# A change to a kernel

A Trainium2 kernel in Tile. Each change is traced through the code before it is run; then its result is given, and at the end why.

## The inputs

From the reference program:

~~~python
D_MODEL = 1024
BATCH = 1
SEQ = 256
DEPTH = 2
CHUNK = 64
N_A = DEPTH // 2
N_B = DEPTH - N_A
N_DENSE = (DEPTH + 1) // 2
N_MOE = DEPTH // 2
GMLP_CHUNK = 128
A_FFN = 6 * D_MODEL
A_HALF = A_FFN // 2
A_GROUPS = 8
A_GROUP_DIM = A_HALF // A_GROUPS
B_HEAD_DIM = 64
B_HEADS = D_MODEL // B_HEAD_DIM
Q_BLOCK = 128
D_FF = ((8 * D_MODEL // 3 + 255) // 256) * 256
N_EXPERTS = 8
TOP_K = 2
D_EXPERT = 7 * D_MODEL // 2
RMS_EPS = 1e-6
NEG_INF = -1e30
HEAD_DIM = 64
ROT_DIM = HEAD_DIM // 4
ROPE_THETA = 500000.0
DIL_GROUPS = ((128, 1), (512, 4), (2048, 16))
HEADS_PER_DIL_GROUP = 2
N_HEADS_A = len(DIL_GROUPS) * HEADS_PER_DIL_GROUP
N_HEADS_B = 6
N_HEADS_M = 4
MOBA_BLOCK = 256
MOBA_TOPK = 3
MOBA_Q_CHUNK = 32
N_MEM = 256
D_FF_2 = 4 * D_MODEL
N_BRANCH = 3
WIDTH_A = N_HEADS_A * HEAD_DIM
WIDTH_A_OUT = HEADS_PER_DIL_GROUP * HEAD_DIM
WIDTH_B = N_HEADS_B * HEAD_DIM
WIDTH_M = N_HEADS_M * HEAD_DIM
D_IN = 3 * WIDTH_A + 3 * WIDTH_B + WIDTH_M + N_BRANCH * D_MODEL
def setup_inputs(seed=0):
    out = dict(first_inputs(seed))
    for name, value in second_inputs(seed + 1).items():
        if name != "x":
            out[name + "_2"] = value
    return out
def setup_inputs(seed=0):
    import zlib
    import numpy as np
    out = dict(_drawn_inputs(seed))
    spreads = {}
    factors = {'a_v_norm_g': 3.173,
     'kv_norm_g': 8.0,
     'kv_b_f': 3.658,
     'k_norm_g': 3.925,
     'b_norm_g': 4.478,
     'q_norm_g': 8.0,
     'norm_mix_2': 3.945,
     'norm_mem_2': 8.0}
    for name, (base, spread) in spreads.items():
        noise = np.random.default_rng([zlib.crc32(name.encode()), seed]).standard_normal(out[name].shape)
        drawn = base * np.exp(spread * noise) if base else spread * noise
        out[name] = jnp.asarray(drawn.astype(out[name].dtype))
    for name, factor in factors.items():
        out[name] = (out[name] * factor).astype(out[name].dtype)
    return out
~~~

## The kernel

This version passes the check below. Parts that the changes do not touch are left out, as marked.

~~~python
from contextlib import ExitStack
import numpy as np
import concourse.bass as bass
import concourse.tile as tile
from concourse import mybir
from concourse._compat import with_exitstack
F32 = mybir.dt.float32
F32R = mybir.dt.float32r
I32 = mybir.dt.int32
U32 = mybir.dt.uint32
AF = mybir.ActivationFunctionType
OP = mybir.AluOpType
P = 128
S = 256
NT = 2
# ... lines 16 to 28 left out
def f32(ap):
    return ap.bitcast(F32)
# ... lines 31 to 35 left out
        self.raw, self.hl, self.rest, self.gains = {}, {}, [], {}
# ... lines 37 to 44 left out
        t = self.raw_pool.tile([P, 2048], F32, name="wraw")
        for c in self.halves(nk * n) if i == 0 else [slice(0, nk * n)]:
            self.nc.sync.dma_start(t[:, c], src[:, c])
        self.raw[i] = t
# ... lines 49 to 124 left out
PAIRS = [(7, 0), (6, 1), (5, 2), (4, 3)]
# ... lines 126 to 249 left out
def tile_two_blocks(ctx: ExitStack, tc: tile.TileContext, a, out):
    nc = tc.nc
    V, A, T, G = nc.vector, nc.scalar, nc.tensor, nc.gpsimd
    X_AXIS = mybir.AxisListType.X
    const = ctx.enter_context(tc.tile_pool(name="const", bufs=1))
    rawp = ctx.enter_context(tc.tile_pool(name="raw", bufs=RAW_BUFS))
# ... lines 256 to 273 left out
        at, o = {}, 0
# ... lines 275 to 308 left out
    V.tensor_scalar(ident, jp, 0.0, None, op0=OP.is_equal)
# ... lines 310 to 314 left out
    T.transpose(bank[7][:, :ng], gstack[:ng, :], ident[:ng, :ng])
    V.tensor_copy(gall[:, :ng], bank[7][:, :ng])
    def more_consts():
        V.tensor_scalar(trs[:, 0, :], jp, 0.0, -1.0, op0=OP.is_lt, op1=OP.mult)
        V.tensor_scalar(trs[:, 1, :], jp, 0.0, None, op0=OP.is_ge)
        V.memset(cmask[:, 0, :], 0.0)
        V.tensor_scalar(cmask[:, 1, :], jp, 0.0, NEG, op0=OP.is_gt, op1=OP.mult)
# ... lines 322 to 326 left out
    dn = bank[4:8]
# ... lines 328 to 331 left out
    def rsqrt(dst, src, n, scale, E):
# ... lines 333 to 335 left out
        E.tensor_scalar(z, src, 0.5 * scale, 0.5 * EPS, op0=OP.mult, op1=OP.add)
        E.tensor_scalar(y.bitcast(I32), z.bitcast(I32), -0.5, float(0x5F3759DF - 0x400000 - (1 << 31)),
                        op0=OP.mult, op1=OP.add)
        for it in range(3):
            o = dst if it == 2 else y
            if n == 1:
                E.tensor_scalar(q, y, y, z, op0=OP.mult, op1=OP.mult)
                E.tensor_scalar(o, q, -1.5, y, op0=OP.add, op1=OP.mult)
            else:
                E.tensor_mul(q, y, y)
                E.tensor_mul(q, q, z)
                E.tensor_scalar(q, q, -1.5, None, op0=OP.add)
                E.tensor_mul(o, y, q)
    def hidden_rstd(t, E=G):
# ... lines 350 to 352 left out
        E.tensor_scalar(halfr[:, t:t + 1], rstd[:, t:t + 1], 0.5, None, op0=OP.mult)
    def rs(t):
        return rstd[:, t:t + 1]
    def half(n):
        return slice(512 * n, 512 * n + 512)
    def sumsq(t, n):
        A.activation(scr, h[:, t, half(n)], AF.Square, accum_out=ss[:, t, n:n + 1])
    def table(func):
        A.activation(warm, gall[:, 0:1], func)
    fills, later, timed = [], [], []
    def after(n, f):
        timed.append([n, f])
    def pump():
# ... lines 366 to 370 left out
        if fills:
            fills.pop(0)()
        elif later:
            later.pop(0)()
    def flush():
        while fills:
            fills.pop(0)()
    def mm3(o, xh, xl, wh, wl, first, last):
        n = len(xh)
        for i in range(n):
            T.matmul(o, xh[i], wh[i], start=first and i == 0, stop=False)
            T.matmul(o, xl[i], wh[i], start=False, stop=False)
        for i in range(n):
            T.matmul(o, xh[i], wl[i], start=False, stop=last and i == n - 1)
# ... lines 385 to 405 left out
    def narrow(key, n, X, evac, zT, b):
# ... lines 407 to 410 left out
        A.activation(zT, b[:n, :S], AF.Copy)
        def back():
            b = tr_ring.next()
            for t in range(NT):
                T.transpose(b[:, n * t:n * t + n], zT[:, P * t:P * t + P], ident[:n, :n])
# ... lines 416 to 418 left out
    def accumulate(t, n, tiles, first, last):
        mm3(dn[2 * t + n], [x[t][0][:, k, :] for x, k, _, _ in tiles], [x[t][1][:, k, :] for x, k, _, _ in tiles],
            [w[0][:, j, half(n)] for _, _, w, j in tiles], [w[1][:, j, half(n)] for _, _, w, j in tiles], first, last)
# ... lines 422 to 424 left out
        tiles = [(x, k, ws[i // 2], i % 2) for i, (x, k) in enumerate(xk)]
# ... lines 426 to 432 left out
    def part_T(src, n, dh, dl, g=None, b=None, scale=1.0):
        b = b or tr_ring.next()
        for k in range(n):
            T.transpose(b[:, P * k:P * k + P], src(k), ident)
        bv = b[:, :P * n].rearrange("p (k t) -> p k t", t=P)
        if g is not None:
            xf = small.tile([P, n, P], F32, name="xf")
            V.tensor_mul(xf, bv, g[:, :, None].to_broadcast([P, n, P]))
            A.activation(dh, xf, AF.Copy)
            V.tensor_sub(dl, xf, f32(dh))
        elif scale != 1.0:
            A.activation(dh, bv, AF.Copy, scale=scale)
            V.scalar_tensor_tensor(dl, bv, scale, f32(dh), op0=OP.mult, op1=OP.subtract)
        else:
            A.activation(dh, bv, AF.Copy)
# ... lines 448 to 450 left out
    def half_T(X, t, n, src, g=None, b=None, scale=1.0):
        part_T(lambda k: src[:, 512 * n + P * k:512 * n + P * k + P], 4,
               X[t][0][:, 4 * n:4 * n + 4, :], X[t][1][:, 4 * n:4 * n + 4, :],
               None if g is None else g[:, 4 * n:4 * n + 4], b, scale)
    def add_h(t, n):
        V.tensor_add(h[:, t, half(n)], h[:, t, half(n)], dn[2 * t + n])
        sumsq(t, n)
    def turn(X, g, more=None):
        def fin(t, n):
# ... lines 460 to 468 left out
            if (t, n) == (1, 1):
                half_T(X, 1, 0, h[:, 1, :], g)
                fills.insert(0, lambda: half_T(X, 1, 1, h[:, 1, :], g))
# ... lines 472 to 481 left out
    for _ in range(16):
        T.transpose(bank[3][:, :P], ident, ident)
    fills += [lambda t=t: half_T(X, t, 1, h[:, t, :], gcol("a"), bank[6 + t]) for t in range(NT)]
    W.slow = 1
    with ExitStack() as ph:
# ... lines 487 to 493 left out
        def spatial_T(q):
            b = tr_ring.next()
            for i in range(4):
                T.transpose(b[:, P * i:P * i + P], wsp[:, 4 * q + i, :], ident)
# ... lines 498 to 500 left out
        def v_out(c):
            def evac(t, ps):
                gv = pa.tile([P, 512], F32, name="gv", bufs=2)
                A.activation(gv, ps, AF.Gelu, scale=rs(t))
                A.activation(scr, gv, AF.Square, accum_out=vss[:, t, c:c + 1])
                V.tensor_mul(vg[t][:, half(c)], gv, gvb[:, half(c)])
            return evac
        for c in range(6):
            if c in (4, 5):
                fills.append(lambda c=c: spatial_T(c - 4))
            if c == 3:
                fills.append(more_consts)
# ... lines 513 to 515 left out
        V.tensor_reduce(rvs, vss, axis=X_AXIS, op=OP.add)
        rsqrt(rv, rvs, NT, 1.0 / A_HALF, V)
        wsps = [pa.tile([P, 8, P], F32, name=f"wsps{t}", tag=f"wsp{t}") for t in range(NT)]
        for t in range(NT):
            V.tensor_scalar(wsps[t], wspT, rv[:, t:t + 1], None, op0=OP.mult)
        us, vs, prod, pT = {}, {}, {}, {}
        bias_s = gcol("s")
        def spatial(g, t):
            b = tr_ring.next()
            T.matmul(b[:, :GRP], wsps[t][:, g, :], vg[t][:, GRP * g:GRP * g + GRP], start=True, stop=True)
            vs[g, t] = pa.tile([P, GRP], F32, name=f"vs{t}", bufs=2)
            A.activation(vs[g, t], b[:, :GRP], AF.Identity, bias=bias_s[:, g:g + 1])
        def u_out(g):
            def evac(t, ps):
                us[g, t] = pa.tile([P, GRP], F32, name="u", tag="gv", bufs=2)
                A.activation(us[g, t], ps, AF.Gelu, scale=rs(t))
# ... lines 532 to 534 left out
        def gate_u(g, t):
            prod[g, t] = pa.tile([P, GRP], F32, name=f"prod{t}", bufs=2)
            V.tensor_mul(prod[g, t], us.pop((g, t)), vs.pop((g, t)))
        def prod_T(g, t):
            if t == 0:
                pT[g] = [tuple(pa.tile([P, 3, P], F32R, name=f"pT{q}{i}", bufs=2) for q in "hl") for i in range(NT)]
            pr = prod.pop((g, t))
# ... lines 542 to 545 left out
        for g in range(8):
            for t in range(NT):
                if g:
                    fills.append(lambda g=g, t=t: (prod_T(g - 1, t), spatial(g, t)))
            up(("au", g), GRP, X, u_out(g))
            flush()
# ... lines 552 to 560 left out
        prod_T(7, 1)
        X = new_xt()
        down([("ao", 10), ("ao", 11)], [out_k(k) for k in range(20, 24)], False, True, turn(X, gcol("f")))
    W.gains["mkv"] = lambda l, b: gcol(f"mem{l}")[:, 4 * b:4 * b + 4]
    XM = {}
    def memory_T(t, n):
        mem = memkv[:, t, half(n)].rearrange("p (k t) -> p k t", t=P)
        A.activation(scr, mem.rearrange("p k t -> p (k t)"), AF.Square, accum_out=mss[:, t, n:n + 1])
        part_T(lambda k: mem[:, k, :], 4, XM[t][0][:, 4 * n:4 * n + 4, :], XM[t][1][:, 4 * n:4 * n + 4, :])
        if n:
# ... lines 571 to 577 stand in the diff
            A.activation(vm[l][:, t, :], ps[:, S:], AF.Copy, scale=rmem[:, t:t + 1])
            def keys_T():
                b = banks.pop(0) if banks else tr_ring.next()
                for k in range(2):
                    T.transpose(b[:, P * k:P * k + P], km[:, P * k:P * k + P], ident)
# ... lines 583 to 589 stand in the diff
        sa, prods, pT = {}, {}, {}
        def a_out(c):
            def evac(t, ps):
                w = FF_COLS[c][1]
                sa[t] = pf.tile([P, 512], F32, name=f"sa{t}")
                A.activation(sa[t][:, :w], ps, AF.Silu, scale=rs(t))
            return evac
        def b_out(c):
            def evac(t, ps):
                w = FF_COLS[c][1]
                prods[c, t] = pf.tile([P, 512], F32, name=f"prod{t}")
                V.scalar_tensor_tensor(prods[c, t][:, :w], ps, rs(t), sa[t][:, :w], op0=OP.mult, op1=OP.mult)
            return evac
        def prod_T(c, t):
# ... lines 604 to 606 left out
            pr = prods.pop((c, t))
            part_T(lambda k: pr[:, P * k:P * k + P], nk, pT[c][t][0][:, :nk, :], pT[c][t][1][:, :nk, :])
        def f_down(b, **kw):
            down([("fo", b)], [(pT[b // 2], 2 * (b % 2) + i) for i in range(2)], b == 0)
        for c, (c0, w) in enumerate(FF_COLS):
            up(("fa", c), w, X, a_out(c))
            if c:
                for t in range(NT):
                    fills.append(lambda c=c, t=t: prod_T(c - 1, t))
            up(("fb", c), w, X, b_out(c))
            flush()
# ... lines 618 to 626 left out
    with ExitStack() as ph:
# ... lines 628 to 641 left out
        def heads_out(q, c):
            def evac(t, ps):
                if c == 0 and t == 0:
                    raws[q] = pb.tile([P, NT, 16, 64], F32, name=q + "raw", tag="raw")
                rr = raws[q][:, t, 8 * c:8 * c + 8, :].rearrange("p h d -> p (h d)")
                A.activation(rr, ps, AF.Copy, scale=rs(t))
                sq = gate[:, t, half(c)]
                A.activation(sq, rr, AF.Square)
                V.tensor_reduce(hss[:, t, 8 * c:8 * c + 8], sq.rearrange("p (h d) -> p h d", d=64),
                                axis=X_AXIS, op=OP.add)
# ... lines 652 to 659 left out
        def heads_T(q, g):
            hT[q, g] = pb.tile([65, 2, S], F32, name=q + "T", bufs=2)
            b = tr_ring.next()
            for i in range(2):
                for t in range(NT):
                    c = S * i + P * t
                    T.transpose(b[:65, c:c + P], aug[q][:, t, 2 * g + i, :], ident)
            A.activation(hT[q, g].rearrange("p h t -> p (h t)"), b[:65], AF.Copy, scale=gqk if q == "k" else 1.0)
        for t, n in TN:
            fills.append(lambda t=t, n=n: half_T(XB, t, n, h[:, t, :], gcol("b")))
# ... lines 670 to 672 left out
        def f_out(t, ps):
            V.scalar_tensor_tensor(z[:, t, :], ps, rs(t), bfb, op0=OP.mult, op1=OP.add)
        f_back = narrow(("f",), 16, X, f_out, pb.tile([16, S], F32, name="fzT", tag="sc", bufs=2), up_ring.next())
        fe, fu, fm, fl = (pb.tile([P, NT, 16], F32, name=n) for n in ("fe", "fu", "fm", "fl"))
        def log_sigmoid():
            f_back()
            A.activation(fe, z, AF.Abs)
            A.activation(fe, fe, AF.Exp, scale=-1.0)
            V.tensor_scalar(fu, fe, 1.0, None, op0=OP.add)
# ... lines 682 to 684 left out
            V.scalar_tensor_tensor(gqk[:64], gq[:64, 0:1], 0.125, gq[:64, 1:2], op0=OP.mult, op1=OP.mult)
            V.tensor_scalar(fm, fu, -1.0, None, op0=OP.add)
# ... lines 687 to 691 left out
            V.tensor_scalar(fm, z, -1.0, 0.0, op0=OP.mult, op1=OP.max)
            V.tensor_add(fl, fl, fm)
        ls = log_sigmoid()
        fills += [lambda: next(ls, None)] * 3
        aug["k"] = heads_norm("k")
        def decay():
            b = tr_ring.next()
            for t in range(NT):
                T.matmul(b[:, 16 * t:16 * t + 16], trs[:, t, :], fl[:, t, :], start=True, stop=True)
            for t in range(NT):
                V.tensor_copy(aug["k"][:, t, :, 64:65], b[:, 16 * t:16 * t + 16].rearrange("p (h o) -> p h o", o=1))
        def v_heads(c):
            def evac(t, ps):
                A.activation(vv[:, t, 8 * c:8 * c + 8, :], ps.rearrange("p (h d) -> p h d", d=64), AF.Copy, scale=rs(t))
            return evac
        up(("q", 0), 512, XB, heads_out("q", 0))
        fills.append(decay)
# ... lines 709 to 711 left out
        fills.append(lambda: heads_T("k", 0))
        up(("v", 0), 512, X, v_heads(0))
        fills.append(lambda: heads_T("q", 0))
        up(("v", 1), 512, X, v_heads(1))
        flush()
        def gate_out(c):
            def evac(t, ps):
                A.activation(gate[:, t, half(c)], ps, AF.Tanh, scale=halfr[:, t:t + 1])
# ... lines 720 to 723 left out
        gs = gate_steps()
        s_ring, o_bank = Ring(dn[0:2]), dn[2]
# ... lines 726 to 729 left out
        def scores(hd):
            b = s_ring.next()
            g, i = divmod(hd, 2)
            for t in range(NT):
                T.matmul(b[:, P * t:P * t + P * (t + 1)], hT["q", g][:, i, P * t:P * t + P],
# ... lines 735 to 738 left out
            for t in range(NT):
                V.tensor_tensor_reduce(s[:, sl[t]], b[:, sl[t]], cmask[:, 1 - t:2, :].rearrange("p a b -> p (a b)"),
                                       -1.0, 3.0e38, OP.add, OP.min, nm[:, t:t + 1])
            for t in range(NT):
                A.activation(s[:, sl[t]], s[:, sl[t]], AF.Exp, scale=-1.0, bias=nm[:, t:t + 1],
                             accum_out=den[:, t, hd:hd + 1])
            sb[hd] = s
        def probs_T(hd):
            b = tr_ring.next()
            s = sb.pop(hd)
            for i in range(3):
                T.transpose(b[:, P * i:P * i + P], s[:, P * i:P * i + P], ident)
            pts[hd] = pb.tile([P, 3, P], F32, name="pt", bufs=2)
            V.tensor_copy(pts[hd], b[:, :3 * P].rearrange("p (k t) -> p k t", t=P))
        def values(hd):
            b = o_bank.rearrange("p (t h d) -> p t h d", t=NT, d=64)
            pt = pts.pop(hd)
            T.matmul(b[:, 0, hd % 4, :], pt[:, 0, :], vv[:, 0, hd, :], start=True, stop=True)
            for i in range(2):
                T.matmul(b[:, 1, hd % 4, :], pt[:, 1 + i, :], vv[:, i, hd, :], start=i == 0, stop=i == 1)
# ... lines 759 to 764 left out
        def gated(g):
            sl = slice(256 * g, 256 * g + 256)
            V.scalar_tensor_tensor(ob[:, :, sl], gate[:, :, sl], 1.0, ob[:, :, sl], op0=OP.add, op1=OP.mult)
        def gated_T(g):
            b = tr_ring.next()
            for t in range(NT):
                for k in range(2):
                    T.transpose(b[:, 256 * t + P * k:256 * t + P * k + P],
                                ob[:, t, 256 * g + P * k:256 * g + P * k + P], ident)
            for t in range(NT):
                bv = b[:, 256 * t:256 * t + 256].rearrange("p (k t) -> p k t", t=P)
                dh, dl = (X[t][q][:, 2 * g:2 * g + 2, :] for q in range(2))
                A.activation(dh, bv, AF.Copy, scale=0.5)
                V.scalar_tensor_tensor(dl, bv, 0.5, f32(dh), op0=OP.mult, op1=OP.subtract)
        scores(0)
        for hd in range(16):
# ... lines 781 to 785 left out
            if hd == 0 or hd % 2 and hd < 15:
                next(gs, None)
# ... lines 788 to 794 left out
        for _ in gs:
# ... lines 796 to 802 left out
        fills.append(lambda: gated_T(3))
# ... lines 804 to 813 left out
    with ExitStack() as ph:
        px = ph.enter_context(tc.tile_pool(name="route", bufs=1))
        ph2 = ph.enter_context(ExitStack())
        pm = ph2.enter_context(tc.tile_pool(name="moe", bufs=2))
        gmb = [pm.tile([P, 512], F32, name="gmb", tag="pTs") for _ in range(2)]
        g_row = row_bcast(a["m_norm_g"], D)
        for n in range(2):
            nc.gpsimd.dma_start(gmb[n], g_row[:, half(n)])
        XN = [[pm.tile([P, KD, P], F32R, name="xn", tag=tag, bufs=b) for tag, b in tags]
# ... lines 823 to 829 left out
        V.tensor_scalar(tie, iota8, 7.0, 1.0e6, op0=OP.is_equal, op1=OP.mult)
        V.tensor_add(tie, tie, iota8)
        before = pm.tile([P, P], F32R, name="before", tag="sas", bufs=1)
        V.tensor_scalar(before, jp, 0.0, None, op0=OP.is_gt)
        ones = pm.tile([P, P], F32R, name="ones", tag="msa", bufs=1)
        V.tensor_scalar(ones, jp, 0.0, 1.0, op0=OP.mult, op1=OP.add)
        gate = px.tile([P, NT, 8], F32, name="mgate")
        slot = px.tile([P, NT, 8], F32, name="slot")
        gate_r = px.tile([P, NT, 8], F32, name="gate_r")
# ... lines 839 to 843 left out
        prod2 = pm.tile([P, 512], F32, name="prods", bufs=1)
        G.memset(prod2[64:P, :], 0.0)
        xts = {}
        def gained(t, n):
            xts[t, n] = pm.tile([P, 512], F32, name="xnt", tag="mpTl" if t else "mpTh")
            G.tensor_mul(xts[t, n], h[:, t, half(n)], gmb[n])
        fills.append(lambda: None)
        fills.extend(lambda t=t, n=n: memory_T(t, n) for t, n in TN)
        down([("bo", 2), ("bo", 3)], [(X, k) for k in range(4, 8)], False, True, turn(XN, gcol("m"), gained))
        W.slow = 2
        mkv = up_steps(("mkv", 0), 512, XM, up_ring, memory_out(0, pm, name="km", tag="msa", bufs=1))
        next(mkv)
        def normed_hi(t, n):
            A.activation(xn[0][:, t, half(n)], xts[t, n], AF.Copy, scale=rs(t))
        def normed(t, n):
            V.scalar_tensor_tensor(xn[1][:, t, half(n)], xts[t, n], rs(t), f32(xn[0][:, t, half(n)]),
                                   op0=OP.mult, op1=OP.subtract)
        flush()
        lg = pm.tile([P, NT, 8], F32, name="lg", bufs=1)
        def route_out(t, ps):
            V.tensor_scalar(lg[:, t, :], ps, rs(t), None, op0=OP.mult)
        r_back = narrow(("r",), 8, XN, route_out, pm.tile([8, S], F32, name="rzT", tag="ohT"), dn[0])
        mx = pm.tile([P, NT, 8], F32, name="mx", bufs=1)
        mi = pm.tile([P, NT, 8], U32, name="mi", bufs=1)
        mif = pm.tile([P, NT, 8], F32, name="mif", bufs=1)
        g2 = pm.tile([P, NT, 2], F32, name="g2", bufs=1)
        hot2 = pm.tile([P, NT, 2, 8], F32, name="hot2", bufs=1)
        msk = pm.tile([P, NT, 8], F32R, name="msk", bufs=1)
# ... lines 872 to 883 left out
        def positions():
            b = tr_ring.next()
            T.matmul(b[:, 0:8], before, msk[:, 0, :], start=True, stop=True)
            T.matmul(b[:, 8:16], ones, msk[:, 0, :], start=True, stop=False)
            T.matmul(b[:, 8:16], before, msk[:, 1, :], start=False, stop=True)
            T.matmul(b[:, 16:24], ones, msk[:, 0, :], start=True, stop=False)
            T.matmul(b[:, 16:24], ones, msk[:, 1, :], start=False, stop=True)
            V.scalar_tensor_tensor(slot, b[:, 0:16].rearrange("p (t e) -> p t e", t=NT), 1.0, f32(msk),
                                   op0=OP.add, op1=OP.mult)
            return b[:, 16:24]
        def by_rank(count):
            key = pm.tile([P, 8], F32, name="rkey", bufs=1)
            cmp = pm.tile([P, 8, 8], F32, name="rcmp", bufs=1)
            sel = pm.tile([P, 8, 8], F32, name="rsel", bufs=1)
            rank = pm.tile([P, 8], F32, name="rank", bufs=1)
            idf = pm.tile([P, 8], F32, name="idf", bufs=1)
            V.scalar_tensor_tensor(key, count, 8.0, tie, op0=OP.mult, op1=OP.add)
            V.tensor_tensor(cmp, key[:, None, :].to_broadcast([P, 8, 8]), key[:, :, None].to_broadcast([P, 8, 8]),
                            op=OP.is_lt)
            V.tensor_reduce(rank, cmp, axis=X_AXIS, op=OP.add)
# ... lines 904 to 906 left out
            V.tensor_reduce(idf, cmp, axis=X_AXIS, op=OP.add)
            V.tensor_copy(ids, idf[0:1, :])
            V.tensor_scalar(base, rank, 4.0, -64.0, op0=OP.is_lt, op1=OP.mult)
            V.tensor_scalar(base, base, 128.0, None, op0=OP.add)
            V.tensor_sub(key, count, base)
            V.tensor_reduce(idf[:, 0:1], key, axis=X_AXIS, op=OP.max)
            V.tensor_scalar(nmax, idf[0:1, 0:1], 128.0, None, op0=OP.add)
            return sel
        def ranked_cols(dst, src, sel):
            for t in range(NT):
                c = pm.tile([P, 8, 8], F32, name="rcmp", bufs=1)
                V.tensor_mul(c, sel, src[:, t, None, :].to_broadcast([P, 8, 8]))
                V.tensor_reduce(dst[:, t, :], c, axis=X_AXIS, op=OP.add)
        def gates():
            V.tensor_scalar(g2[:, :, 0:1], g2[:, :, 1:2], 1.0, None, op0=OP.add)
            V.reciprocal(g2[:, :, 0:1], g2[:, :, 0:1])
            for t in range(NT):
                V.scalar_tensor_tensor(gate[:, t, :], hot2[:, t, 1, :], g2[:, t, 1:2], hot2[:, t, 0, :],
                                       op0=OP.mult, op1=OP.add)
                V.tensor_scalar(gate[:, t, :], gate[:, t, :], g2[:, t, 0:1], None, op0=OP.mult)
        free = list(bank[2:4])
        def pair_hot(p):
            l, s_ = PAIRS[p]
            r = pair[p] = {}
            r["oh"] = pm.tile([P, NT, 2 * P], F32R, name="oh", bufs=1)
            for t in range(NT):
                V.tensor_scalar(r["oh"][:, t, 0:P], iota1, slot_r[:, t, l:l + 1], None, op0=OP.is_equal)
                V.tensor_scalar(r["oh"][:, t, P:].rearrange("p (a b) -> p a b", b=64),
                                iota1[:, None, 0:64].to_broadcast([P, 2, 64]), slot_r[:, t, s_:s_ + 1], None,
                                op0=OP.is_equal)
        def pair_turn(p):
            l, s_ = PAIRS[p]
            r = pair[p]
            r["ohT"] = pm.tile([P, 2, NT, P], F32R, name="ohT")
            b = free.pop(0)
            for q in range(2):
                for t in range(NT):
# ... lines 944 to 959 stand in the diff
                r["xl"] = tuple(pm.tile([P, KD, P], F32R, name=f"xg{i}", bufs=1) for i in "hl")
                r["xs"] = pm.tile([P, KD, P], F32R, name="xgs")
            b = free.pop(0)
            for k in range(2):
                f0 = P * (2 * j + k)
                for t in range(NT):
                    T.matmul(b[:, 192 * k:192 * k + 192], xn[q][:, t, f0:f0 + P], r["oh"][:, t, 0:192],
                             start=t == 0, stop=t == NT - 1)
            bv = b[:, :384].rearrange("p (k c) -> p k c", c=192)
            A.activation(r["xl"][q][:, 2 * j:2 * j + 2, :], bv[:, :, 0:P], AF.Copy)
            A.activation(r["xs"][:, 2 * j:2 * j + 2, 64 * q:64 * q + 64], bv[:, :, P:], AF.Copy)
            free.append(b)
        def pair_scatter(p, i, t, n):
            r = pair[p]
# ... lines 974 to 980 stand in the diff
            def g():
                if not done:
# ... lines 983 to 995 stand in the diff
            def a_out(ps):
                sa[0] = pm.tile([P, 512], F32, name="sa", tag="msa", bufs=1)
                A.activation(sa[0], ps, AF.Silu)
            def b_out(ps, c):
                pr = pm.tile([P, 512], F32, name="prod", tag="mprod", bufs=1)
                V.tensor_mul(pr, ps, sa[0])
                def turn_():
                    b = free.pop(0)
                    for k in range(4):
                        T.transpose(b[:, P * k:P * k + P], pr[:, P * k:P * k + P], ident)
                    bv = b.rearrange("p (k t) -> p k t", t=P)
                    if c in WHOLE:
                        pT[c] = pm.tile([P, 4, P], F32, name="pTw", tag="mpTh")
                        A.activation(pT[c], bv, AF.Copy)
                    else:
                        pT[c] = tuple(pm.tile([P, 4, P], F32R, name=f"pT{q}", tag=f"mpT{q}") for q in "hl")
                        A.activation(pT[c][0], bv, AF.Copy)
                        V.tensor_sub(pT[c][1], bv, f32(pT[c][0]))
                    free.append(b)
                turned[c] = once(turn_)
                after(4, turned[c])
            def out(k):
                c = k // 2
                if c in WHOLE:
                    w = cur[0].take(("mo", e, k))
                    for n in range(2):
                        for i in range(2):
                            T.matmul(dn[n], pT[c][:, 2 * (k % 2) + i, :], w[:, i, half(n)], start=False, stop=False)
                else:
                    wh, wl = cur[0].take(("mo", e, k))
                    ks = [2 * (k % 2) + i for i in range(2)]
                    for n in range(2):
                        mm3(dn[n], [pT[c][0][:, j, :] for j in ks], [pT[c][1][:, j, :] for j in ks],
# ... lines 1029 to 1035 stand in the diff
                    for nm in ("ma", "mb"):
                        ps = free.pop(0)
                        for i in range(2):
                            wh, wl = cur[0].take((nm, e, c, i))
                            ks = range(4 * i, 4 * i + 4)
                            mm3(ps, [xh[:, k, :] for k in ks], [xl[:, k, :] for k in ks],
                                [wh[:, k, :] for k in range(4)], [wl[:, k, :] for k in range(4)], i == 0, i == 1)
                            if i:
                                a_out(ps) if nm == "ma" else b_out(ps, c)
                                free.append(ps)
# ... lines 1046 to 1051 left out
        def small_steps(p):
            e = PAIRS[p][1]
            sa, pT, turned = {}, {}, {}
            def mm2(o, x, wh, wl, first, last):
                n = len(x)
                for j, w in enumerate((wh, wl)):
                    for i in range(n):
                        T.matmul(o, x[i], w[i], start=first and i + j == 0, stop=last and j == 1 and i == n - 1)
            def a_out(ps):
                s_ = sa[0] = pm.tile([64, 512], F32, name="sas", bufs=1)
                A.activation(s_, ps[64:P, :], AF.Copy)
                V.tensor_add(s_, ps[0:64, :], s_)
                sa[1] = once(lambda: A.activation(s_, s_, AF.Silu))
                after(2, sa[1])
            def b_out(ps, c):
                pr = prod2
                sa[1]()
                A.activation(pr[0:64, :], ps[64:P, :], AF.Copy)
                V.tensor_add(pr[0:64, :], ps[0:64, :], pr[0:64, :])
                V.tensor_mul(pr[0:64, :], pr[0:64, :], sa[0])
                def turn_():
                    b = free.pop(0)
                    for k in range(4):
                        T.transpose(b[:, P * k:P * k + P], pr[:, P * k:P * k + P], ident)
                    bv = b.rearrange("p (k t) -> p k t", t=P)[:, :, 0:64]
                    pT[c] = pm.tile([P, 4, P], F32R, name="pTs")
                    A.activation(pT[c][:, :, 0:64], bv, AF.Copy)
                    V.tensor_sub(pT[c][:, :, 64:P], bv, f32(pT[c][:, :, 0:64]))
                    free.append(b)
                turned[c] = once(turn_)
                after(4, turned[c])
            def out(k):
                wh, wl = cur[0].take(("mo", e, k))
                x = [pT[k // 2][:, 2 * (k % 2) + i, :] for i in range(2)]
                for n in range(2):
# ... lines 1087 to 1093 stand in the diff
                    for nm in ("ma", "mb"):
                        ps = free.pop(0)
                        for i in range(2):
                            wh, wl = cur[0].take((nm, e, c, i))
                            mm2(ps, [x[:, 4 * i + k, :] for k in range(4)], [wh[:, k, :] for k in range(4)],
                                [wl[:, k, :] for k in range(4)], i == 0, i == 1)
                            if i:
                                a_out(ps) if nm == "ma" else b_out(ps, c)
                                free.append(ps)
                            yield
# ... lines 1104 to 1108 left out
        pair = {}
# ... lines 1110 to 1124 left out
        pair_hot(0)
        next(mkv)
        for n in range(2):
            for t in range(NT):
                normed(t, n)
        for _ in mkv:
            pass
        flush()
        pair_turn(0)
        for q in range(2):
            for j in range(4):
# ... lines 1136 to 1144 stand in the diff
            wh, wl = w[0]
            xh, xl = XM[t]
            ks = range(4 * i, 4 * i + 4)
            mm3(dn[t], [xh[:, k, :] for k in ks], [xl[:, k, :] for k in ks], [wh[:, k, :] for k in range(4)],
                [wl[:, k, :] for k in range(4)], i == 0, i == 1)
            if i:
                kv1(t, dn[t])
        def stepper(key):
            if key[0] == "mkv":
                memory_step(*key[2:])
                cur[0].step()
                return
            big = key[1] >= 4
            if key[1] not in gens:
                p = [q[0 if big else 1] for q in PAIRS].index(key[1])
                gens[key[1]] = (large_steps if big else small_steps)(p)
            next(gens[key[1]])
        for key in expert_order():
            stepper(key)
            pump()
            if key[0] == "mkv":
                continue
            big = key[1] >= 4
# ... lines 1168 to 1175 stand in the diff
                    while later:
                        later.pop(0)()
            if key == ("mo", key[1], 13):
# ... lines 1179 to 1187 stand in the diff
            def hot():
                r["oh"] = pool.tile([P, NT, P], F32R, name="oh")
                for t in range(NT):
                    V.tensor_scalar(r["oh"][:, t, :], iota1, base[:, e:e + 1], slot[:, t, e:e + 1],
                                    op0=OP.add, op1=OP.is_equal)
            def hot_T():
                r["ohT"] = pool.tile([P, NT, P], F32R, name="ohT")
                r["xg"] = tuple(pool.tile([P, KD, P], F32R, name=f"xg{q}") for q in "hl")
                b = tr_ring.next()
                for t in range(NT):
                    T.transpose(b[:, P * t:P * t + P], f32(r["oh"][:, t, :]), ident)
                A.activation(r["ohT"], b[:, :S].rearrange("p (t q) -> p t q", q=P), AF.Copy)
            def gather(q, n):
                b = sg_ring.next()
                for k in range(4):
                    f0 = 512 * n + P * k
                    for t in range(NT):
                        T.matmul(b[:, P * k:P * k + P], xn[q][:, t, f0:f0 + P], r["oh"][:, t, :],
                                 start=t == 0, stop=t == NT - 1)
                A.activation(r["xg"][q][:, 4 * n:4 * n + 4, :], b.rearrange("p (k t) -> p k t", t=P), AF.Copy)
            return [hot, hot_T] + [lambda q=q, n=n: gather(q, n) for q in range(2) for n in range(2)]
        def scatter(e, r, t, n):
            b = sg_ring.next()
            for q in range(2):
                T.matmul(b, r["ohT"][:, t, :], r["y"][q][:, half(n)], start=q == 0, stop=q == 1)
            V.scalar_tensor_tensor(h[:, t, half(n)], b, gate[:, t, e:e + 1], h[:, t, half(n)],
                                   op0=OP.mult, op1=OP.add)
        def expert(pool, e, r):
            sa, prods, pT = {}, {}, {}
            def a_out(t, ps):
                sa[0] = pool.tile([P, 512], F32, name="sa", tag="msa")
# ... lines 1219 to 1224 left out
            def prod_T(c):
                pT[c] = tuple(pool.tile([P, 4, P], F32R, name=f"pT{q}", tag=f"mpT{q}") for q in "hl")
                pr = prods.pop(c)
                part_T(lambda k: pr[:, P * k:P * k + P], 4, *pT[c])
            def out_block(k, first, last):
                w = cur[0].take(("mo", e, k))
                ks = [(pT[k // 2], 2 * (k % 2) + i, i) for i in range(2)]
                for n in range(2):
                    mm3(dn[n], [x[0][:, k, :] for x, k, _ in ks], [x[1][:, k, :] for x, k, _ in ks],
                        [w[0][:, i, half(n)] for _, _, i in ks], [w[1][:, i, half(n)] for _, _, i in ks],
                        first, last)
                    if last:
                        A.activation(r["y"][0][:, half(n)], dn[n], AF.Copy)
                        V.tensor_sub(r["y"][1][:, half(n)], dn[n], f32(r["y"][0][:, half(n)]))
# ... lines 1239 to 1273 left out
    fills += [lambda t=t: half_T(X, t, 1, h[:, t, :], gcol("mix0")) for t in range(NT)]
    for l in range(2):
        with ExitStack() as ph:
# ... lines 1277 to 1295 left out
            def pairs_T(nm, n, t):
                b = tr_ring.next()
                for k in range(n):
                    c = zo[nm] + P * k
                    T.transpose(b[:, P * k:P * k + P], zq[:, t, c:c + P], ident)
                p0 = pair0[nm]
                A.activation(qkT[:, p0:p0 + n, P * t:P * t + P], b[:, :P * n].rearrange("p (k t) -> p k t", t=P),
                             AF.Copy, scale=0.125 if nm[0] == "q" else 1.0)
            def z_out(nm, w):
                def evac(t, ps):
# ... lines 1306 to 1309 left out
                    A.activation(dst, ps, AF.Copy, scale=rs(t))
                    if nm[0] != "v":
                        if nm != "qm":
                            rotate(nm, t)
                        nxt.append(lambda: pairs_T(nm, w // P, t))
                return evac
            nxt = []
            for nm, c0, w in ZU:
                fills += nxt
                nxt.clear()
                up((nm, l), w, X, z_out(nm, w))
            flush()
# ... lines 1322 to 1325 left out
            def gate_out(c):
                def evac(t, ps):
                    A.activation(gts[:, t, c // 2, half(c % 2)], ps, AF.Tanh, scale=halfr[:, t:t + 1])
                return evac
            def proj(t, n, br, XO, k0, tiles):
                b = g_ring.next()
                ks = range(k0, k0 + len(tiles))
                mm3(b, [XO[0][:, k, :] for k in ks], [XO[1][:, k, :] for k in ks],
                    [w[0][:, j, half(n)] for w, j in tiles], [w[1][:, j, half(n)] for w, j in tiles], True, True)
                gt, y = gts[:, t, br, half(n)], gts[:, t, 2, half(n)]
                V.scalar_tensor_tensor(gt, gt, 1.0, b, op0=OP.add, op1=OP.mult)
# ... lines 1337 to 1347 left out
            gs = gate_steps()
            XO = {}
            def heads_o(u, t, n, slot):
                if u not in XO:
                    XO[u] = tuple(pl.tile([P, 4, P], F32R, name=f"xo{q}") for q in "hl")
                src = ob.pop((u, t)) if u == "m" else ob[u]
# ... lines 1354 to 1366 left out
            def scores(u):
# ... lines 1368 to 1371 left out
                for g in range(ng_):
# ... lines 1373 to 1375 left out
                    T.matmul(b[:, nk * g:nk * g + nk], qkT[r, qp, P * t:P * t + P], kt, start=True, stop=True)
# ... lines 1377 to 1382 left out
                else:
# ... lines 1384 to 1386 left out
                    V.tensor_tensor_reduce(s[:, :n], b[:, :n], mk, -1.0, 3.0e38, OP.add, OP.min, nm)
                    src, sc = s, -1.0
                A.activation(s[:, :n], src[:, :n], AF.Exp, scale=sc, bias=nm,
                             accum_out=den[:, dcol[u]:dcol[u] + 1])
                sb[u] = (s, n // P, b)
            def probs_T(u):
                s, n, b = sb.pop(u)
                pt = pts[u] = pl.tile([P, 6, P], F32, name="pt", bufs=2)
                for i in range(n):
                    o = a_tr[:, P * i:P * i + P] if i < 4 else b[:, 2 * P + P * i:3 * P + P * i]
                    T.transpose(o, s[:, P * i:P * i + P], ident)
                m = min(n, 4)
                V.tensor_copy(pt[:, :m, :], a_tr[:, :P * m].rearrange("p (k t) -> p k t", t=P))
                if n > 4:
                    A.activation(pt[:, 4:, :], b[:, 6 * P:8 * P].rearrange("p (k t) -> p k t", t=P), AF.Copy)
            def values(u):
                kind, i, t = u
                pt = pts.pop(u)
# ... lines 1405 to 1414 left out
                for j, (k, v) in enumerate(ops):
                    T.matmul(o, pt[:, k, :], v, start=j == 0, stop=j == len(ops) - 1)
                last = {("m", 3, 1): 0, ("b", 5, 0): 8, ("b", 5, 1): 16}.get(u)
                if last is not None:
# ... lines 1419 to 1433 left out
            for i, u in enumerate(units):
                if i + 1 < len(units):
                    scores(units[i + 1])
                next(gs, None)
                if u in twice:
                    pump()
                    next(gs, None)
                probs_T(u)
                if i:
                    done = units[i - 1]
                    values(done)
                    if done == ("m", 3, 1):
                        fills += [lambda t=t: heads_o("m", t, 2, 2 * t) for t in range(NT)]
# ... lines 1447 to 1557 left out
~~~

## The check

Each version is built for the chip and then run in the instruction-level simulator with its race detector on. The run must end, and the outputs must be finite and agree with the reference within bounds. A version can fail by a data race, a semaphore race, a deadlock, NaN or inf, wrong values, a read of memory that it has not written, or a refusal by the build. The simulator fills memory that was never written with NaN and refuses most reads of bytes that still belong to an earlier tile. Tile gives a tile its slot at its first write; tiles of one tag take their slots in the order in which the code first writes them, while other ready work may be reordered; a deadlock over slots is found when the kernel is built.

## Change 1, to the kernel above

~~~diff
--- before.py
+++ after.py
@@ -571,7 +571,7 @@
             mst = small.tile([P, 1], F32, name="mst")
             G.tensor_add(mst, mss[:, t, 0:1], mss[:, t, 1:2])
             rsqrt(rmem[:, t:t + 1], mst, 1, 1.0 / D, G)
-    def memory_out(l, pool, banks=None, **kw):
+    def memory_out(l, pool, banks=None, turns=None, **kw):
         def evac(t, ps):
             km = pool.tile([P, S], F32, **kw)
             A.activation(km, ps[:, :S], AF.Copy, scale=rmem[:, t:t + 1])
@@ -583,7 +583,7 @@
                 A.activation(kmT[l][:, :, P * t:P * t + P], b[:, :S].rearrange("p (k t) -> p k t", t=P), AF.Copy)
                 if banks is not None:
                     banks.append(b)
-            fills.append(keys_T)
+            (fills if turns is None else turns).append(keys_T)
         return evac
     with ExitStack() as ph:
         pf = ph.enter_context(tc.tile_pool(name="ffn", bufs=2))
@@ -944,16 +944,6 @@
                     T.transpose(b[:, S * q + P * t:S * q + P * t + P], f32(r["oh"][:, t, P * q:P * q + P]), ident)
             A.activation(r["ohT"], b.rearrange("p (q t s) -> p q t s", q=2, t=NT), AF.Copy)
             free.append(b)
-        def pair_gates(p):
-            r = pair[p]
-            b = free.pop(0)
-            for q in range(2):
-                for t in range(NT):
-                    T.matmul(b[:, 8 * q:8 * q + 8], f32(r["oh"][:, t, P * q:P * q + P]), gate_r[:, t, :],
-                             start=t == 0, stop=t == NT - 1)
-            r["g"] = pm.tile([P, 16], F32, name="gs")
-            A.activation(r["g"], b[:, 0:16], AF.Copy)
-            free.append(b)
         def pair_gather(p, q, j):
             r = pair[p]
             if (q, j) == (0, 0):
@@ -974,7 +964,9 @@
             b = free.pop(0)
             for q in range(2):
                 T.matmul(b, r["ohT"][:, i, t, :], r["y"][i][q][:, half(n)], start=q == 0, stop=q == 1)
-            V.tensor_add(h[:, t, half(n)], h[:, t, half(n)], b)
+            e = PAIRS[p][i]
+            V.scalar_tensor_tensor(h[:, t, half(n)], b, gate_r[:, t, e:e + 1], h[:, t, half(n)],
+                                   op0=OP.mult, op1=OP.add)
             free.append(b)
         def once(f):
             done = []
@@ -983,13 +975,12 @@
                     done.append(1)
                     f()
             return g
-        def slot_out(r, i, pos, n):
+        def slot_out(r, i, n):
             if i not in r.setdefault("y", {}):
                 r["y"][i] = [pm.tile([P, D], F32R, name=f"y{q}", bufs=1) for q in "hl"]
-            y, g = r["y"][i], r["g"][:, 8 * i + pos:8 * i + pos + 1]
-            A.activation(y[0][:, half(n)], dn[2 * i + n], AF.Copy, scale=g)
-            V.scalar_tensor_tensor(y[1][:, half(n)], dn[2 * i + n], g, f32(y[0][:, half(n)]),
-                                   op0=OP.mult, op1=OP.subtract)
+            y = r["y"][i]
+            A.activation(y[0][:, half(n)], dn[2 * i + n], AF.Copy)
+            V.tensor_sub(y[1][:, half(n)], dn[2 * i + n], f32(y[0][:, half(n)]))
         def large_steps(p):
             e = PAIRS[p][0]
             sa, pT, turned = {}, {}, {}
@@ -1029,7 +1020,7 @@
                             [wh[:, i, half(n)] for i in range(2)], [wl[:, i, half(n)] for i in range(2)],
                             k == 0, k == 13)
                         if k == 13:
-                            slot_out(pair[p], 0, e, n)
+                            slot_out(pair[p], 0, n)
             for c in range(8):
                 if c < 7:
                     xh, xl = pair[p]["xl"]
@@ -1087,7 +1078,7 @@
                     mm2(dn[2 + n], x, [wh[:, i, half(n)] for i in range(2)], [wl[:, i, half(n)] for i in range(2)],
                         k == 0, k == 13)
                     if k == 13:
-                        slot_out(pair[p], 1, e, n)
+                        slot_out(pair[p], 1, n)
             for c in range(8):
                 if c < 7:
                     x = pair[p]["xs"]
@@ -1136,9 +1127,9 @@
                 pair_gather(0, q, j)
         free[:0] = bank[0:2]
         after(4, lambda: (gates(), ranked_cols(gate_r, gate, sel)))
-        after(8, lambda: pair_gates(0))
         gens = {}
-        kv1 = memory_out(1, pm, free, name="km", tag="msa", bufs=1)
+        turns = []
+        kv1 = memory_out(1, pm, free, turns, name="km", tag="oh", bufs=1)
         def memory_step(i, t, w={}):
             if t == 0:
                 w[0] = cur[0].take(("mkv", 1, i))
@@ -1168,8 +1159,7 @@
             p = [q[0 if big else 1] for q in PAIRS].index(key[1])
             if big and p + 1 < len(PAIRS):
                 if key[2:] == (5, 0):
-                    later += [lambda p=p: pair_hot(p + 1), lambda: None, lambda p=p: pair_turn(p + 1),
-                              lambda p=p: pair_gates(p + 1)]
+                    later += [lambda p=p: pair_hot(p + 1), lambda: None, lambda p=p: pair_turn(p + 1)]
                 if key[0] == "mb" and key[2:] == (6, 1):
                     later += [lambda p=p, q=q, j=j: pair_gather(p + 1, q, j) for q in range(2) for j in range(4)]
                 if key == ("mo", key[1], 13):
@@ -1179,9 +1169,10 @@
                 later += [lambda: None] * (2 if big or p + 1 < len(PAIRS) else 0)
                 later += [lambda p=p, i=1 - big, t=t, n=n: pair_scatter(p, i, t, n) for n in range(2) for t in range(NT)]
         assert not timed
-        flush()
         while later:
             later.pop(0)()
+        for f in turns:
+            f()
         ph2.close()
         sg_ring = Ring(dn[2:4])
         def prep_steps(pool, e, r):
~~~

### Trace

1. The diff, in order:
   - `memory_out` gains `turns=None`. `keys_T` goes to `turns` when a list is given, otherwise to `fills`.
   - `pair_gates` is deleted, with its tile "gs" [P,16], its four matmuls and one bank from `free`.
   - `pair_scatter`: `tensor_add` becomes `scalar_tensor_tensor(h, b, gate_r[:, t, e:e+1], h, mult, add)`.
   - `slot_out` loses `pos` and the gate scale. `y` is now the raw hi/lo split of `dn`.
   - The two callers drop `e`.
   - `after(8, pair_gates(0))` goes. `turns = []` appears, and km for layer 1 moves from tag "msa" to tag "oh", still `bufs=1`.
   - `later` loses the `pair_gates(p + 1)` entry.
   - At the end `flush()` goes, and `for f in turns: f()` runs after `later` is empty.

2. Is the gate index right? The old matmul moved `gate_r[:, t, :]` through the one-hot, giving eight columns per slot, and picked column `e`, with `e = PAIRS[p][0]` for large and `PAIRS[p][1]` for small. The new `e = PAIRS[p][i]` with `i=1 - big` gives 0 for big and 1 for small. For p=0 the columns are 7 and 0, and for p=3 they are 4 and 3. `pair_hot` builds the one-hot from `slot_r[:, t, l:l + 1]` in the same rank numbering, so the columns agree.

3. Is the arithmetic the same? A one-hot row selects one token, so gating the slot before the scatter equals gating the token after it. The small expert has its 64 slots twice (`"p (a b) -> p a b", b=64`), and the scatter sums the two halves. The gate multiplies that sum, which is linear. Empty slots were gated by zero before; now they are dropped by the zero row of `ohT`. Their gathered inputs are zero, so `y` is finite.

4. Are the operands legal? `b` is the single PSUM tensor input, `h` is in SBUF, and `gate_r[:, t, e:e+1]` is a [P,1] F32 pointer scalar. All start at partition 0. The Trainium skill (PSUM page) allows VectorE one tensor input from PSUM, and this has one. In `slot_out`, `tensor_sub` also has one PSUM input, `dn`, and an SBUF view of `y[0]`.

5. Is `gate_r` written before it is read? `after(4, lambda: (gates(), ranked_cols(gate_r, gate, sel)))` is kept. The first `pair_scatter` enters `later` only at `("mo", e, 13)`, many keys after the fourth pump. `gate_r` lives in `px`, which outlives `pm`. Tile orders the access, so this one is sound.

6. Does removing `pair_gates` unbalance `free`? It popped one bank and appended it back, so the rotation changes but not the membership. It was also the only printed reader of "gs". `assert not timed` is not endangered by one entry fewer.

7. The slot of tag "oh". `r["oh"]` is [P,2,256] F32R, which is 2048 bytes, with `bufs=1`. km is [P,256] F32, 1024 bytes, with `name="km", tag="oh", bufs=1`. It fits in the one slot, so there is no new space. The tiles of this tag are now the `r["oh"]` tiles of the four pairs plus km(0) and km(1).

8. When is km(0) released? Its readers are the transposes `T.transpose(b[:, P * k:P * k + P], km[...], ident)` in `keys_T`. Before, `keys_T` entered `fills`. The loop does `stepper(key)` and then `pump()`, and pump takes `fills` ahead of `later`, so `keys_T(0)` was written in the code in the pump after the (i=1, t=0) step. Now it sits in `turns` until the whole `expert_order()` loop and all of `later` have been issued.

9. When is km(1) written? `memory_step` calls `kv1(t, dn[t])` when i is 1, for t=0 and t=1, both inside the loop. So km(1)'s first write, `A.activation(km, ps[:, :S], ...)`, comes in code before `keys_T(0)`. With one slot it must wait for km(0)'s last reader, which appears only after the loop. The question is whether the scheduler can lift `keys_T(0)` ahead of the blocked write.

10. What does `keys_T(0)` need? It needs km(0), `ident`, and `b = banks.pop(0)`, a fixed PSUM bank from `free`. Emitted last, that bank comes after its earlier users: expert matmuls, turns, and the scatters of pair 3. Those must finish with the bank first. Reordering therefore helps only if none of them depends on km(1) or on a later "oh" tile.

11. Chain through `dn`: km(1)'s activation reads `dn[1]`, and so does the vm copy. Large experts accumulate in `dn[n]`, n = 0 and 1, starting at `k == 0`. If any large expert's `mo` run follows the mkv steps, its first matmul into `dn[1]` waits for km(1), km(1) waits for `keys_T(0)`, and `keys_T(0)` waits for its bank, last used by the scatters or turns of experts behind that matmul. That is a closed cycle.

12. Chain through "oh": if mkv comes before `pair_hot(3)`, queued at key (5,0) of pair 2's large expert, the next `r["oh"]` needs the slot that km(0) and km(1) hold until `turns` runs. Gather, the experts and the scatters of that pair follow from it, and then the bank that `keys_T(0)` wants. This is a second cycle of the same kind.

13. Where do the mkv keys stand? `expert_order()` is left out. They need `dn[0:2]` idle, so they stand before a large `mo` run, between pairs, or after the last large one. Only the last of these leaves no later `dn[1]` or "oh" user. Then `keys_T(0)` waits on banks whose users do not themselves read km(1), and whether the scheduler could issue it first is open. So steps 11 and 12 together show a cycle for every placement except that one.

14. The lost `flush()`: with `keys_T` gone from `fills`, no printed line of the loop fills the list, and an earlier `flush()` emptied it before the loop. `kmT[1]` is still written before the layer loop, by `turns` ahead of `ph2.close()`. Nothing is dropped.

15. Weighing: the gate rewrite holds by steps 2 to 5. The riskiest part is two km tiles in a one-slot tag whose only releasing reads are postponed past both. For most placements of mkv this is a slot cycle that the build finds. A pass remains possible if mkv stands after the last large expert. No data race is in view, since Tile places the waits for the accesses that it sees. The forecast is a deadlock over the slot of tag "oh".

Verdict before the run: it deadlocks (chance of passing: 33 in 100).

### Result

The version deadlocked.

~~~text
DeadlockException: Deadlock detected!
Tile km_11195 (needed by I-11196, InstActivation from kernel.py::577) is waiting for a slot of tag 'oh' of pool 'moe' (bufs=1); all of that tag's slots are held by km_11139.
Tile wraw_11200 (needed by I-11201, InstDMACopy from kernel.py::47) is waiting for a slot of tag 'wraw' (without tag= or offset=, a tile's tag is its name) of pool 'raw' (bufs=6); all of that tag's slots are held by wraw_11036, wraw_11068, wraw_11105, wraw_11111, wraw_11125, wraw_11163.
If the tiles on a line above must be live at the same time, raise bufs= for their tag or give some of them another tag.
  line 1545, in kernel: with tile.TileContext(nc) as tc:
~~~

## Trying a fix

Steps 8 and 9 found it: km_11139 holds the single 'oh' slot until `turns`, while km_11195 at line 577 needs it; wraw_11200 is stuck alongside. Both keys must coexist: one [P, NT, S] tile is 2048 bytes, the size of `r["oh"]`, and keeps the deferral.

~~~diff
--- before.py
+++ after.py
@@ -573,6 +573,9 @@
             rsqrt(rmem[:, t:t + 1], mst, 1, 1.0 / D, G)
     def memory_out(l, pool, banks=None, turns=None, **kw):
+        kms = []
         def evac(t, ps):
-            km = pool.tile([P, S], F32, **kw)
+            if not kms:
+                kms.append(pool.tile([P, NT, S], F32, **kw))
+            km = kms[0][:, t, :]
             A.activation(km, ps[:, :S], AF.Copy, scale=rmem[:, t:t + 1])
             A.activation(vm[l][:, t, :], ps[:, S:], AF.Copy, scale=rmem[:, t:t + 1])
~~~

The second activation writes the other row of a tile that already has its slot, so neither km write waits for a deferred transpose. The footprint does not grow: tags "oh" and "msa" already hold 2048-byte tiles. The remaining risk is the left-out `expert_order()`: a `pair_hot` issued after the layer-1 memory keys would wait on the same slot, as step 12 warns. The choice of tag "oh" makes a late placement more likely than not. Chance of passing: 72 in 100.

The patched version passed the check.

The pass confirms that one `[P, NT, S]` tile ends the wait between the two km writes and that no later `pair_hot` needs "oh"; it was not run on a chip. The patch cures the fault for the check, and the deferral and tag "oh" both stay. It also reshapes the layer-0 call, whose "msa" tile now lives until both its transposes are done; that part was not tested alone. The forecast's placement of the keys was a guess about left-out lines.

## Why change 1 failed

Tiles of one tag are first written in code order, a rule stated with the check, so a reader written in the code after the next tile's first write frees a one-slot tag in time only if it can be issued ahead of that write. Here it was not: km_11139 still held the slot when the build stopped. `keys_T(0)` also takes `b = banks.pop(0)` after that bank's earlier work, which is the likely reason. How that work, and the stopped weights, depend on km(1) lies in left-out lines.

Before the change, `fills.append(keys_T)` let `pump()` issue the transposes before the next t.

On a chip. The build stops while the instructions are being ordered, so no program exists and nothing reaches a chip.

The trace in hindsight. The forecast was right. Steps 8 and 9 decided it.

Step 6 is false in "the only printed reader of "gs"": `pair_gates` wrote that tile, and the old `slot_out` read it through `r["g"]`.

Step 12's chain was conditional on the left-out `expert_order()`, and its condition was not met. The patched version also holds "oh" until `turns` runs and passes, so no `pair_hot` writes that tag of `pm` after the memory keys.

Step 11's chain through `dn[1]` also rests on that unseen order, and the pass does not settle it: in the patched version km's second write has no slot to wait for. Step 13's exception therefore stays unproven, and a pass under it did not come about. The gate rewrite of steps 2 to 5 stands in the patched version.

To carry over. When a tile's last read is postponed past a loop that writes the next tile of the same tag, count the live tiles against `bufs`, and check what the postponed reader itself waits for, such as a shared PSUM bank.
